# A change to a kernel

A Trainium2 kernel in Tile. Each change is traced through the code before it is run; then its result is given, and at the end why.

## The inputs

From the reference program:

~~~python
D_MODEL = 1024
BATCH = 1
SEQ = 512
DEPTH = 1
CTX_LEN = 256
GRID_W = 64
EPS = 1e-6
MIX_WIDTH = D_MODEL
GLA_WIDTH = MIX_WIDTH // 2
DIFF_WIDTH = MIX_WIDTH - GLA_WIDTH
GLA_HEADS = 4
GLA_DV = GLA_WIDTH // GLA_HEADS
GLA_DK = GLA_DV // 2
GLA_QK = GLA_HEADS * GLA_DK
GLA_GATE_RANK = 16
GLA_GATE_NORM = 16.0
GLA_CHUNK = 64
DIFF_HEADS = 4
DIFF_DV = DIFF_WIDTH // DIFF_HEADS
DIFF_DH = DIFF_DV // 2
ROPE_BASE = 10000.0
ROPE_AXIS_DIM = DIFF_DH // 2
Q_BLOCK = 128
FFN_HIDDEN = ((8 * D_MODEL // 3 + 255) // 256) * 256
IN_SIZES = (GLA_QK, GLA_QK, GLA_WIDTH, GLA_WIDTH, 2 * GLA_GATE_RANK, DIFF_WIDTH, DIFF_WIDTH, DIFF_WIDTH)
W_IN_COLS = sum(IN_SIZES)
CHUNK = 64
D_FF = 2816
A_HEADS = 8
A_HEAD_DIM = 64
A_Q_W = A_HEADS * A_HEAD_DIM
IDX_HEADS = 8
IDX_DIM = 64
TOPK_MAX = 256
B_HEADS = 8
QK_NOPE = 64
QK_ROPE = 32
V_DIM = 64
Q_LORA = 384
KV_LORA = 256
B_V_W = B_HEADS * V_DIM
ROPE_THETA = 10000.0
NUM_BUCKETS = 32
MAX_DISTANCE = 128
IN_COLS = sum(IN_SIZES_2)
def setup_inputs(seed=0):
    out = dict(first_inputs(seed))
    for name, value in second_inputs(seed + 1).items():
        if name != "x":
            out[name + "_2"] = value
    return out
def setup_inputs(seed=0):
    import zlib
    import numpy as np
    out = dict(_drawn_inputs(seed))
    spreads = {}
    factors = {'b_mod': 3.929,
     'norm1_g': 8.0,
     'gla_gate_bias': 8.0,
     'gla_norm_g': 8.0,
     'diff_q_norm_g': 8.0,
     'diff_k_norm_g': 8.0,
     'diff_lambda_q': 8.0,
     'diff_lambda_k': 8.0,
     'diff_norm_g': 36.022,
     'norm2_g': 8.0,
     'b_ada_2': 4.072,
     'g_ffn1_2': 8.0,
     'g_mix_2': 7.828,
     'g_cq_2': 8.0,
     'w_uq_2': 3.414,
     'g_ckv_2': 8.0,
     'w_uk_2': 3.861,
     'rel_bias_2': 20.722,
     'g_ffn2_2': 7.447}
    for name, (base, spread) in spreads.items():
        noise = np.random.default_rng([zlib.crc32(name.encode()), seed]).standard_normal(out[name].shape)
        drawn = base * np.exp(spread * noise) if base else spread * noise
        out[name] = __import__('jax').numpy.asarray(drawn.astype(out[name].dtype))
    for name, factor in factors.items():
        out[name] = (out[name] * factor).astype(out[name].dtype)
    return out
~~~

## The kernel

This version passes the check below. Parts that the changes do not touch are left out, as marked.

~~~python
from contextlib import ExitStack
from itertools import islice
import numpy as np
import concourse.bass as bass
import concourse.tile as tile
from concourse import mybir
from concourse._compat import with_exitstack
F32 = mybir.dt.float32
F32R = mybir.dt.float32r
BF16 = mybir.dt.bfloat16
I32 = mybir.dt.int32
U8 = mybir.dt.uint8
# ... lines 13 to 16 left out
NCX = 256
KD = 8
EPS = 1e-6
# ... lines 20 to 45 left out
    row, col = (t // 64).astype(np.float32), (t % 64).astype(np.float32)
    inv = (np.float32(10000.0) ** (-np.arange(16, dtype=np.float32) / np.float32(16))).astype(np.float32)
# ... lines 48 to 92 left out
def pack(inp):
# ... lines 94 to 97 left out
    sm = {}
# ... lines 99 to 101 left out
        sm[a] = _feat(g[b][0])
# ... lines 103 to 111 left out
    order, _ = _bucket_steps()
# ... lines 113 to 119 left out
    sm["rb_prev"] = np.tile(rp, (4, 1))
    out["smalls"] = np.ascontiguousarray(np.concatenate([sm[n].reshape(128, w) for n, w in _SMALLS], axis=1))
    cst = _constants()
    out["const_a"] = np.ascontiguousarray(np.concatenate([cst[n] for n in _CONST_A], axis=1))
    out["const_rope"] = np.ascontiguousarray(np.concatenate([cst["cos"], cst["sin"]], axis=1))
    out["const_gla"] = np.ascontiguousarray(np.concatenate([cst["levels"]], axis=1))
    out["const_seg"] = cst["seg"]
# ... lines 127 to 134 stand in the diff
    out["w_fm"] = _rows(np.concatenate([gk, gq, gr], axis=1), 8)
    out["w_gd"] = np.ascontiguousarray(np.tile(gd.reshape(8, 128, 32).transpose(1, 0, 2), (1, 1, 4))).reshape(128, 1024)
    def tokw(v, per):
        kt, n = v.shape[0] // 128, v.shape[1]
# ... lines 139 to 142 left out
    up = g["gla_gate_up"][0].reshape(2, 16, 2, 128)
# ... lines 144 to 165 left out
    out["w_oa"] = _rows(g["w_o_a_2"][0], 4)
    out["w_ob"] = _rows(g["w_o_b_2"][0], 4)
    out["w_out2"] = _rows(g["w_out_2"][0], 8)
    return out
@with_exitstack
def kernel_body(ctx: ExitStack, tc: tile.TileContext, A: dict, out: bass.AP, dbg=None):
    nc = tc.nc
    V, SC, PE, GP = nc.vector, nc.scalar, nc.tensor, nc.gpsimd
    const = ctx.enter_context(tc.tile_pool(name="const", bufs=1))
    sp = ctx.enter_context(tc.tile_pool(name="s", bufs=1))
    sq_p = ctx.enter_context(tc.tile_pool(name="sq", bufs=5))
    wr = ctx.enter_context(tc.tile_pool(name="wr", bufs=3))
    wh = ctx.enter_context(tc.tile_pool(name="wh", bufs=8))
    wl = ctx.enter_context(tc.tile_pool(name="wl", bufs=8))
    dram = ctx.enter_context(tc.tile_pool(name="dram", bufs=1, space=bass.MemoryType.DRAM))
    tiny = ctx.enter_context(tc.tile_pool(name="tiny", bufs=10))
    ps_p = ctx.enter_context(tc.tile_pool(name="ps", bufs=1, space=bass.MemoryType.PSUM))
    def S(name, dt=F32):
        return sp.tile([128, 1024], dt, tag="a", name=name, bufs=NA)
    def E(name, dt=F32):
        return sp.tile([128, 1024], dt, tag="e", name=name, bufs=NE)
    def D(name, dt=F32):
        return sp.tile([128, 1024], dt, tag="d", name=name, bufs=ND)
    def SQ(name):
        return sq_p.tile([128, 256], F32, tag="sq", name=name)
    def T(name, n=4, dt=F32):
        t = tiny.tile([128, 16], dt, tag="t", name=name)
        return t[:, :n]
# ... lines 194 to 196 left out
    def G(name="g"):
        return ps_p.tile([128, 512], F32, tag="g", name=name, bufs=PG)
    def B(name="a"):
        return ps_p.tile([128, 512], F32, tag="b", name=name, bufs=PB)
    def C(name="c"):
        return ps_p.tile([128, 512], F32, tag="c", name=name, bufs=PC)
    def see(name, ap):
# ... lines 204 to 220 stand in the diff
        o += w
    xs = []
    def x_tiles(src, queue):
        xs[:] = [D(f"x{i}") for i in range(4)]
        for i in range(4):
# ... lines 226 to 235 stand in the diff
    SC.activation(csil, c3, AF.Silu)
    modx = const.tile([128, 48], F32, name="modx")
    modc = const.tile([128, 16], F32, name="modc")
    mod2 = const.tile([128, 72], F32, name="mod2")
    def mod_raw(src):
        raw = wr.tile([128, 1024], F32, tag="raw", name="raw")
        nc.sync.dma_start(out=raw, in_=src)
        return raw
    def mod_close(ps, dst, bias):
# ... lines 245 to 247 left out
        r = T("modr", 8)
        V.tensor_reduce(r, q8(t), axis=AX.X, op=ALU.add)
        V.tensor_tensor(dst, r, bias, op=ALU.add)
    def mod_mm(p, lhsT, src, first, last):
# ... lines 252 to 258 stand in the diff
            c = csil[:, ci * 8 + k:ci * 8 + k + 1]
            if pool:
                SC.activation(raw if k else acc, raw, AF.Copy, scale=c)
                if k:
                    GP.tensor_tensor(acc, acc, raw, op=ALU.add)
            elif k == 0:
# ... lines 265 to 270 stand in the diff
        mod_close(p[:, :256], dst, bias)
    class Pieces:
        def __init__(self, tiles, width):
            self.tiles, self.width = tiles, width
# ... lines 275 to 278 left out
    def split_w(raw, n, eng=None):
        hi = wh.tile([128, 512], F32R, tag="hi", name="hi")
        lo = wl.tile([128, 512], F32R, tag="lo", name="lo")
# ... lines 282 to 290 stand in the diff
        PE.matmul(ps, lhsT=whi, rhs=xh, start=first, stop=False)
        PE.matmul(ps, lhsT=whi, rhs=xl, start=False, stop=False)
        PE.matmul(ps, lhsT=wlo, rhs=xh, start=False, stop=last)
    def mul(w, kt, ps, f, ks=None):
        hi, lo = w
        for k in ks or range(kt):
            c = slice(k * 128, k * 128 + 128)
            xh, xl = f(k)
            mm3(ps, hi[:, c], lo[:, c], xh, xl, k == 0, k == kt - 1)
    def half(f, hf):
        return lambda k: tuple(a[:, hf * 256:hf * 256 + 256] for a in f(k))
    def proj(src, kt, jobs, eng=None):
        w = load_w(src, kt * 128, eng)
        for ps, f in jobs:
            mul(w, kt, ps, f)
    def proj_halves(srcs, kt, outs, f):
        ws = [load_w(s, kt * 128) for s in srcs]
        for hf in range(2):
            for k in range(kt):
                c = slice(k * 128, k * 128 + 128)
# ... lines 311 to 318 stand in the diff
                xh, xl = f(k)
                hi, lo = us[k // per]
                c = slice((k % per) * n, (k % per) * n + n)
# ... lines 322 to 328 stand in the diff
            for _ in g:
                pass
    def chain(*gens):
        for g in gens:
            yield from g
    def step(g, n):
        for _ in islice(g, n):
            pass
    def pipeline(units, fill=None, n=0):
        live, units = [], iter(units)
        while True:
            for u in list(live):
                if next(u, StopIteration) is StopIteration:
                    live.remove(u)
            u = next(units, None)
            if u is not None:
                next(u)
                live.append(u)
            elif not live:
                return
            if fill is not None:
                step(fill, n)
# ... lines 351 to 356 stand in the diff
        for _ in range(3):
            V.scalar_tensor_tensor(t, y, -0.5, y, op0=ALU.mult, op1=ALU.mult)
# ... lines 359 to 379 stand in the diff
        pr = C("nbc")
        PE.matmul(pr[:, :256], lhsT=ones, rhs=dg, start=True, stop=True)
        return pr[:, :256]
    def modulated(ks, src, r, gs, sh, dst):
        for k in ks:
            hi, lo, *t = dst(k)
            t = t[0] if t else SQ("mt")
            V.scalar_tensor_tensor(t, src(k), gs[:, k:k + 1], r, op0=ALU.mult, op1=ALU.mult)
            SC.activation(hi, t, AF.Identity, bias=sh[:, k:k + 1])
            V.scalar_tensor_tensor(lo, t, sh[:, k:k + 1], hi.bitcast(F32), op0=ALU.add, op1=ALU.subtract)
    def gains(g, scale, name):
        t = const.tile([128, 8], F32, name=name)
        V.scalar_tensor_tensor(t, scale, 1.0, g, op0=ALU.add, op1=ALU.mult)
        return t
    def pair(t):
        return t[:, 0:512], t[:, 512:1024]
    def xh_(hf):
# ... lines 397 to 407 stand in the diff
        x = xk(m) if hf is None else xh_(hf)(m)
        V.scalar_tensor_tensor(x, ps, gate[:, m:m + 1], x, op0=ALU.mult, op1=ALU.add)
    def out_gemm(srcs, kt, f2, gate, after, halves=False, fill=0, last=None):
        if not halves:
            ms = range(4 if after is not None else KD)
            two = [(load_w(srcs[m], kt * 128), G("dn")) for m in range(2)]
            for ks in (range(kt - 1), range(kt - 1, kt)):
                for w, ps in two:
                    mul(w, kt, ps, f2(None), ks)
            for m in ms:
# ... lines 418 to 424 stand in the diff
                add_out(ps, m, gate)
                if m > 1:
                    for _ in range(fill):
                        bg()
        else:
            ws = [load_w(srcs[m], kt * 128) for m in range(4)]
            pss = [B("dn") for _ in range(4)]
            for hf in range(2):
                for m in range(4):
                    mul(ws[m], kt, pss[m][:, hf * 256:hf * 256 + 256], f2(hf))
            for m in range(4):
                add_out(pss[m], m, gate)
# ... lines 437 to 448 stand in the diff
    def bg():
        while background:
            try:
                next(background[0])
                return
            except StopIteration:
# ... lines 455 to 461 stand in the diff
                V.tensor_tensor(dsh, sh[:, 4:8], sh[:, 0:4], op=ALU.subtract)
                misc_.append(dsh)
# ... lines 464 to 470 stand in the diff
                return hi[:, c], lo[:, c], tt[k // 4, hf][:, c]
            modulated(range(KD), xh_(hf), r, misc_[0], sh, dst)
# ... lines 473 to 497 left out
    def ffn(name, h, gate, after, fill=1, before=None):
        N, f, combine = h
        src = lambda i, x: A[name + "_in"][i][:, x * 1024:x * 1024 + 1024]
        def prep(i):
            a, b, n = S("wga"), S("wup"), S("wsum")
            nc.sync.dma_start(out=b, in_=src(i, 1))
            nc.sync.dma_start(out=a, in_=src(i, 0))
            q0, q1 = slice(0, 512), slice(512, 1024)
# ... lines 506 to 515 stand in the diff
            for k in range(4):
                cw, cx = slice(k * 128, k * 128 + 128), slice(k * 256, k * 256 + 256)
                mm3(ps, hi[:, cw], lo[:, cw], xh[:, cx], xl[:, cx], k == 0, k == 3)
# ... lines 519 to 542 left out
        def close(u, g_, up):
            V.tensor_tensor(u[:, 0:512], g_, up, op=ALU.mult)
            hd = D("hid", F32R)
# ... lines 546 to 552 stand in the diff
        hid, gi = [], 0
        for pgt, pup in ps:
            u = E("u")
            SC.activation(u[:, 0:512], pgt, AF.Silu)
            hid.append(close(u, u[:, 0:512], pup))
        for i in range(2, NHID):
# ... lines 559 to 567 left out
            if i + 1 == k0 + n:
                out_gemm(A[f"{name}_out{gi}"], n, by_half(lambda k: pair(hid[k])), gate, after if i + 1 == NHID else None,
                         fill=fill, last=more)
                hid, gi = [], gi + 1
    gs_c = const.tile([128, 8], F32, name="gs_c")
    gs_1 = const.tile([128, 8], F32, name="gs_1")
    hx = [D(f"hx{k}", F32R) for k in range(KD)]
    hcp = [D(f"hc{k}", F32R) for k in range(4)]
    hx_k = lambda k: pair(hx[k])
# ... lines 577 to 622 stand in the diff
    nbias = const.tile([128, 4], F32, name="nbias")
    V.tensor_scalar(nbias, sm["gate_bias"], -1.0, None, op0=ALU.mult)
    ga = [S(f"ga{i}") for i in range(3)]
    gu = [S(f"gu{i}") for i in range(3)]
    for n, a in ((512, 0), (256, 512)):
        pss = [B("gt") for _ in range(4)]
        for zi, ps in enumerate(pss):
            r = slice(32 * zi, 32 * zi + 32)
            PE.matmul(ps[:, :n], lhsT=gup[r], rhs=gdn[r, a:a + n], start=True, stop=True, tile_position=(32 * zi, 0))
        for zi, ps in enumerate(pss):
            ti, c0 = (2, zi * 256) if a else (zi // 2, (zi % 2) * 512)
            SC.activation(gu[ti][:, c0:c0 + n], ps[:, :n], AF.Identity, scale=-1.0, bias=nbias[:, zi:zi + 1])
    for t, u in zip(ga, gu):
        V.tensor_scalar(t, u, 30.0, None, op0=ALU.min)
# ... lines 637 to 639 left out
        SC.activation(t, t, AF.Ln, bias=1.0)
    for t, u in zip(ga, gu):
        V.tensor_tensor(u, u, t, op=ALU.max)
    cf, eb, cec = S("cf"), S("eb"), S("cec")
    tb = const.tile([128, 8], F32, name="tb")
    for p in range(2):
        c = slice(p * 512, p * 512 + 512)
        V.tensor_tensor_scan(cf[:, c], seg[:, 0:512], gu[0][:, c], 0.0, op0=ALU.mult, op1=ALU.add)
        V.tensor_tensor_scan(eb[:, c], seg[:, 0:512], gu[1][:, c], 0.0, op0=ALU.mult, op1=ALU.add)
        for z in range(2):
            c = slice(z * 512 + p * 256, z * 512 + p * 256 + 256)
            V.tensor_tensor_scan(cec[:, c], seg[:, 512:768], gu[2][:, c], 0.0, op0=ALU.mult, op1=ALU.add)
    V.tensor_copy(tb, c4(eb)[:, :, 127])
    V.tensor_tensor(eb, eb, gu[1], op=ALU.subtract)
    V.tensor_tensor(cec[:, 512:1024], cec[:, 512:1024], gu[2][:, 512:1024], op=ALU.subtract)
# ... lines 655 to 668 stand in the diff
            return lambda k: tuple(a[:, t * 128:t * 128 + 128] for a in hc_k(k))
        return lambda k: tuple(a[:, (t - 2) * 128:(t - 2) * 128 + 128] for a in hx_k(k))
    def tok_store(dst):
        def put(t):
            return lambda ps: SC.copy(dst[t // 2][:, (t % 2) * 512:(t % 2) * 512 + 512], ps)
        return [(tok_k(t), put(t)) for t in range(6)]
    gv = [S(f"gv{i}") for i in range(3)]
# ... lines 676 to 681 left out
    st = []
    def state(srcs, prev, a, dst):
        kk = S("ktok")
        ps = B("kT")
        i = 0
        for k_ap, _ in srcs:
# ... lines 688 to 691 left out
        ps = B("st")
# ... lines 693 to 723 left out
        V.tensor_tensor(c4(kx[0]), cl_b, c4(cf), op=ALU.subtract)
        SC.activation(kx[0], kx[0], AF.Exp, scale=-1.0 / 16)
        SC.activation(kx[1], eb, AF.Exp, scale=-1.0 / 16)
# ... lines 727 to 786 left out
        SC.activation(qf, cf, AF.Exp, scale=-1.0 / 16)
        V.tensor_tensor(qf, qf, gq, op=ALU.mult)
        V.tensor_tensor(c4(qb), tb_b, c4(eb), op=ALU.subtract)
        SC.activation(qb, qb, AF.Exp, scale=-1.0 / 16)
        V.tensor_tensor(qb, qb, gq, op=ALU.mult)
# ... lines 792 to 835 left out
    def normed(ps, which, t, scale2, dst_=None):
# ... lines 837 to 859 left out
        GP.tensor_tensor(g8(a2), g8(a), y.unsqueeze(2).to_broadcast([128, 8, 64]), op=ALU.mult)
        return a2
    def flip(a):
        pt = B("dnT")
        for hd in range(4):
            PE.transpose(pt[:, hd * 128:hd * 128 + 128], a[:, hd * 128:hd * 128 + 128], ident)
        return pt
    rows = lambda c: (slice(64 * c, 64 * c + 64), slice(64 - 64 * c, 128 - 64 * c))
# ... lines 868 to 882 stand in the diff
        def go(ps):
            if t % 2 == 0:
                qn.append(D("qn"))
            normed(ps, 0, t, 0.125, qn_t(t - 2))
        return go
    def stack_q(qt):
        pt = flip(qn_t(qt))
# ... lines 890 to 896 left out
    dv = [D(f"dv{i}") for i in range(3)]
    dvt = lambda t: dv[t // 2][:, (t % 2) * 512:(t % 2) * 512 + 512]
    qn = []
    gr = []
    def gr_proj():
# ... lines 902 to 914 stand in the diff
    emit(fill)
    fill = proj_tok(A["w_dk"], KD, 2, 512, [(tok_k(t), put_k(t)) for t in range(6)])
# ... lines 917 to 927 stand in the diff
            ts[q // 2][x] = D("mx", F32R)
        return ts[q // 2][x].rearrange("p (h i) -> p h i", h=4)[:, :, (q % 2) * 128:(q % 2) * 128 + 128]
    Qs, po_, fac_ = {}, {}, {}
    def unit(qt, hd):
        if hd == 0:
# ... lines 933 to 939 stand in the diff
        for c in range(2):
            for i in range(3):
                d = sx[c][:, i * 256:i * 256 + 256] if i < 2 else sc[:, c * 256:c * 256 + 256]
                for x, r in enumerate((slice(0, 128), slice(0, 64))):
# ... lines 944 to 951 left out
        es = [E("e0"), E("e1")]
# ... lines 953 to 992 left out
        pt = G("doT")
        for hd in range(4):
            PE.transpose(pt[:, hd * 128:hd * 128 + 128], od[:, hd * 128:hd * 128 + 128], ident)
        SC.activation(tile_of(dmx, qt, 0), c4(pt), AF.Copy, scale=dng[:, 0:1])
        V.scalar_tensor_tensor(tile_of(dmx, qt, 1), c4(pt), dng[:, 0:1], tile_of(dmx, qt, 0).bitcast(F32), op0=ALU.mult, op1=ALU.subtract)
    def merge():
        for t in gr:
            th = S("grt")
            SC.activation(th, t, AF.Tanh, scale=0.5)
            V.scalar_tensor_tensor(t, th, 1.0, t, op0=ALU.add, op1=ALU.mult)
        yield
        for ch in range(4):
            pt = G("gT")
            for hd in range(4):
                o = (hd % 2) * 512 + (ch % 2) * 256 + (hd // 2) * 128
                PE.transpose(pt[:, hd * 128:hd * 128 + 128], ogn[ch // 2][:, o:o + 128], ident)
            t = S("gm_")
            for i in range(2):
                V.scalar_tensor_tensor(c4(t[:, i * 256:i * 256 + 256]), c4(pt[:, i * 256:i * 256 + 256]), dng[:, 1:2],
# ... lines 1012 to 1018 stand in the diff
            ts = gmx if k < 4 else dmx
            return tuple(ts[hf][x][:, (k % 4) * 256:(k % 4) * 256 + 256] for x in range(2))
# ... lines 1021 to 1054 left out
        SC.activation(cb, cb, AF.Sin, scale=-1.0, bias=hpi)
# ... lines 1056 to 1082 left out
        pj, thr = rel[:, 512:1024], rel[:, 128:256]
# ... lines 1084 to 1103 left out
    h, go = norm_f(sm["norm2_g"], modx[:, 32:40], modx[:, 24:32], "gs_2")
# ... lines 1105 to 1107 left out
    h_, go = norm_f(sm["g_ffn1"], mod2[:, 8:16], mod2[:, 0:8], "gs_3")
# ... lines 1109 to 1111 left out
    h2_k, go = norm_x(sm["g_mix"], mod2[:, 32:40], mod2[:, 24:32], "gs_4")
# ... lines 1113 to 1125 left out
        SC.activation(hi_ap, ps, AF.Copy, scale=scale)
        V.scalar_tensor_tensor(lo_ap, ps, scale, hi_ap.bitcast(F32), op0=ALU.mult, op1=ALU.subtract)
# ... lines 1128 to 1136 left out
    ps = G()
# ... lines 1138 to 1140 left out
    ps = G()
    proj(A["w2"][5], KD, [(ps, h2_k)])
    SC.copy(misc[:, 0:512], ps)
    pt = C("mT")
# ... lines 1145 to 1161 left out
        for qt in range(1, 4):
# ... lines 1163 to 1179 left out
        for qt in range(1, 4):
# ... lines 1181 to 1190 left out
        ps = C("rt")
        PE.matmul(ps, lhsT=cs["perm"], rhs=src, start=True, stop=True)
# ... lines 1193 to 1199 left out
        kt, nb = n // 128, 512 // n
        us = [load_w(src[u], per * n, None, n * (512 // n)) for u in range(KD // per)]
        v, parts = T("lss", 4), []
        sq = E("lsq")
# ... lines 1204 to 1234 left out
        ps = G("lp")
        for hf in range(2):
# ... lines 1237 to 1263 left out
        kp = E("kp")
        rotate(misc[:, 0:512], slice(64, 96), kp[64:96, 0:512])
        for hd in range(8):
# ... lines 1267 to 1287 left out
        ps = G()
# ... lines 1289 to 1292 left out
    def gates():
        for m in range(KD):
            sigs[m] = S("sig")
            for z in range(2):
                ps = G("gl")
                proj(A["w2"][11 + 8 * z + m], KD, [(ps, h2_k)], GP if m < 4 else None)
                SC.activation(sigs[m][:, z * 512:z * 512 + 512], ps, AF.Tanh, scale=0.5)
# ... lines 1300 to 1306 stand in the diff
    def softmax(ps, e, pool):
        mx = M("mx")
        V.tensor_reduce(mx[:, 0:1], ps, axis=AX.X, op=ALU.max, negate=True)
        SC.activation(e, ps, AF.Exp, bias=mx[:, 0:1], accum_out=mx[:, 2:3])
        V.reciprocal(mx[:, 3:4], mx[:, 2:3])
        if pool:
            GP.tensor_tensor(e, e, mx[:, 3:4].to_broadcast([128, e.shape[1]]), op=ALU.mult)
        else:
            V.tensor_scalar(e, e, mx[:, 3:4], None, op0=ALU.mult)
    bo = {}
    def unit_b(hp, qt):
        nk = 128 * (qt + 1)
        ps = [B("bs") for _ in range(2)]
# ... lines 1320 to 1325 left out
        es = [E("be") for _ in range(2)]
# ... lines 1327 to 1338 left out
        for j in range(qt + 1):
            for e_ in range(2):
                hd = 2 * hp + e_
                PE.matmul(po[64 * e_:64 * e_ + 64, qt * 128:qt * 128 + 128],
                          lhsT=vb[j // 2][:, (j % 2) * 512 + hd * 64:(j % 2) * 512 + hd * 64 + 64],
                          rhs=es[e_][:, 512 + j * 128:640 + j * 128], start=j == 0, stop=j == qt,
                          tile_position=(0, 64 * e_))
        if qt == 3:
            split(ob[hp][:, 0:512], ob[hp][:, 512:1024], po)
    see("ob", ob[0].bitcast(F32))
    emit(qap)
    def mix_fill():
        some = islice(gate, 6)
        for i in range(19):
            step(pick, 2)
# ... lines 1354 to 1356 left out
    fill = mix_fill()
    pipeline([unit_b(hp, qt) for hp in range(4) for qt in range(4)], fill, 1)
    emit(pick)
    ka = kas[0]
    pj, thr = tabs["rel"][:, 512:1024], tabs["rel"][:, 128:256]
    oa = [[D(f"oa{i}{x}", F32R) for x in range(2)] for i in range(2)]
    ao = {}
    def unit_a(qt, g0):
        nk = 128 * (qt + 1)
        nf = max(nk, 256)
        ps = [B("as") for _ in range(2)]
        for x_ in range(2):
# ... lines 1369 to 1372 left out
            PE.matmul(ps[x_][:, :nk], lhsT=sel[:, g * 128:g * 128 + 128], rhs=mn(qt)[:, :nk], start=False, stop=False)
            stp = S("stp", F32).bitcast(BF16)
# ... lines 1375 to 1381 stand in the diff
                              tile_position=(0, 32 * s_))
# ... lines 1383 to 1389 stand in the diff
            for j in range(qt + 1):
                PE.transpose(pt[:, j * 128:j * 128 + 128], e[:, j * 128:j * 128 + 128], ident)
            SC.copy(e[:, 512:512 + nk], pt[:, :nk])
# ... lines 1393 to 1404 left out
        for x in range(2):
            for e_ in range(2):
                r_in, r_out = slice(64 * x, 64 * x + 64), slice(64 * e_, 64 * e_ + 64)
                q0 = (qt % 2) * 128 + x * 64
# ... lines 1409 to 1415 stand in the diff
    for m in range(KD):
        while m not in sigs or len(sigs) < min(m + 2, KD):
            step(gate, 2)
# ... lines 1419 to 1422 left out
        for hf in range(2):
# ... lines 1424 to 1428 left out
        V.tensor_tensor(u[:, 0:512], u[:, 0:512], u[:, 512:1024], op=ALU.add)
        split(y[m][:, 0:512], y[m][:, 512:1024], u[:, 0:512])
# ... lines 1431 to 1442 stand in the diff
    from concourse.bass_utils import run_bass_kernel_spmd
    arrays = {f"in_{k}_dram": v for k, v in pack(inputs).items()}
# ... lines 1445 to 1452 left out
~~~

## The check

Each version is built for the chip and then run in the instruction-level simulator with its race detector on. The run must end, and the outputs must be finite and agree with the reference within bounds. A version can fail by a data race, a semaphore race, a deadlock, NaN or inf, wrong values, a read of memory that it has not written, or a refusal by the build. The simulator fills memory that was never written with NaN and refuses most reads of bytes that still belong to an earlier tile. Tile gives a tile its slot at its first write; tiles of one tag take their slots in the order in which the code first writes them, while other ready work may be reordered; a deadlock over slots is found when the kernel is built.

## Change 1, to the kernel above

~~~diff
--- before.py
+++ after.py
@@ -127,8 +127,8 @@
     out["const_chunk"] = np.ascontiguousarray(np.concatenate([cst["chunkrow"], cst["chunkkey"]], axis=1))
     out["pos"] = g["positions_2"].reshape(1, NT)
     out["w_mod"] = _modw(g["w_mod"][0][:, 2048:])
-    w = g["w_mod"][0][:, :2048].reshape(8, 128, 2, 2, 512)
-    out["w_mod0"] = np.ascontiguousarray(w.transpose(3, 0, 1, 2, 4)).reshape(2, 8, 128, 1024)
+    w = g["w_mod"][0][:, :2048].reshape(4, 2, 128, 2, 4, 256)
+    out["w_mod0"] = np.ascontiguousarray(w.transpose(4, 0, 2, 1, 3, 5)).reshape(4, 4, 128, 1024)
     out["w_ada"] = _modw(g["w_ada_2"][0])
     w = g["w_in"][0]
     gq, gk, gv, gr, gd, dq, dk, dv = np.split(w, np.cumsum([256, 256, 512, 512, 32, 512, 512])[:7], axis=1)
@@ -204,17 +204,16 @@
         if dbg is not None and name in dbg:
             nc.sync.dma_start(out=dbg[name], in_=ap)
     c3 = const.tile([128, 24], F32, name="c3")
-    nc.scalar.dma_start(out=c3, in_=A["c3"])
+    nc.sync.dma_start(out=c3, in_=A["c3"])
     widths = {"ident": 128, "perm": 128, "dmask": 32, "freq": 16, "steps": 1, "q4mask": 32}
     ca = const.tile([128, sum(widths.values())], F32, name="ca")
-    nc.scalar.dma_start(out=ca, in_=A["const_a"])
+    nc.sync.dma_start(out=ca, in_=A["const_a"])
     cs, o = {}, 0
     for n in _CONST_A:
         cs[n] = ca[:, o:o + widths[n]]
         o += widths[n]
     ident = cs["ident"]
     smalls = const.tile([128, sum(w for _, w in _SMALLS)], F32, name="smalls")
-    nc.scalar.dma_start(out=smalls, in_=A["smalls"])
     sm, o = {}, 0
     for n, w in _SMALLS:
         sm[n] = smalls[:, o:o + w]
@@ -226,10 +225,17 @@
             queue.dma_start(out=xs[i], in_=src[:, 2 * i:2 * i + 2, :])
     def xk(k):
         return xs[k // 2][:, (k % 2) * 512:(k % 2) * 512 + 512]
+    wm = {}
+    def load_mod0(q):
+        for kp in range(4):
+            wm[q, kp] = S("wm")
+            nc.sync.dma_start(out=wm[q, kp], in_=A["w_mod0"][q, kp])
+    load_mod0(0)
+    nc.sync.dma_start(out=smalls, in_=A["smalls"])
     cT = [S(f"cT{i}") for i in range(2)]
     for i in range(2):
-        nc.scalar.dma_start(out=cT[i], in_=A["ctxT"][:, 4 * i:4 * i + 4, :])
-    x_tiles(A["xT"], nc.scalar)
+        nc.sync.dma_start(out=cT[i], in_=A["ctxT"][:, 4 * i:4 * i + 4, :])
+    x_tiles(A["xT"], nc.sync)
     ones = const.tile([128, 128], F32, name="ones")
     V.memset(ones, 1.0)
     csil = const.tile([128, 24], F32, name="csil")
@@ -252,7 +258,7 @@
         for g in range(4):
             PE.matmul(p[32 * g:32 * g + 32, :256], lhsT=lhsT, rhs=src[:, 256 * g:256 * g + 256],
                       start=first, stop=last, tile_position=(0, 32 * g))
-    def mod_vec(src, ci, dst, bias, pool=False):
+    def mod_vec(src, ci, dst, bias, pool=False, late=0):
         acc = D("macc")
         for k in range(KD):
             raw = mod_raw(src[k])
@@ -265,6 +271,8 @@
                 V.tensor_scalar(acc, raw, c, None, op0=ALU.mult)
             else:
                 V.scalar_tensor_tensor(acc, raw, c, acc, op0=ALU.mult, op1=ALU.add)
+            yield
+        for _ in range(late):
             yield
         p = C("modp")
         mod_mm(p, ones[:, :32], acc, True, True)
@@ -282,9 +290,12 @@
         SC.copy(hi[:, :n], raw)
         (eng or V).tensor_tensor(lo[:, :n], raw, hi[:, :n].bitcast(F32), op=ALU.subtract)
         return hi, lo
-    def load_w(src, n, eng=None, width=512):
+    def load_raw(src, n):
         raw = wr.tile([128, 1024], F32, tag="raw", name="raw")
         nc.sync.dma_start(out=raw[:, :n], in_=src)
+        return raw
+    def load_w(src, n, eng=None, width=512, raw=None):
+        raw = load_raw(src, n) if raw is None else raw
         ts = [split_w(raw[:, o:min(o + width, n)], min(width, n - o), eng) for o in range(0, n, width)]
         return tuple(Pieces(t, width) for t in zip(*ts))
     def mm3(ps, whi, wlo, xh, xl, first, last):
@@ -311,8 +322,9 @@
                 xh, xl = f(hf)(k)
                 for (hi, lo), ps in zip(ws, outs):
                     mm3(ps[:, hf * 256:hf * 256 + 256], hi[:, c], lo[:, c], xh, xl, k == 0, k == kt - 1)
-    def proj_tok(src, kt, per, n, toks):
-        us = [load_w(src[u], per * n) for u in range(kt // per)]
+    lates = []
+    def proj_tok(src, kt, per, n, toks, raw=None):
+        us = [load_w(src[u], per * n, GP if u == 3 else None, 512, None if u else raw) for u in range(kt // per)]
         for f, evac in toks:
             ps = G("ptok")
             for k in range(kt):
@@ -322,7 +334,11 @@
                 PE.matmul(ps[:, :n], lhsT=xh, rhs=hi[:, c], start=k == 0, stop=False)
                 PE.matmul(ps[:, :n], lhsT=xh, rhs=lo[:, c], start=False, stop=False)
                 PE.matmul(ps[:, :n], lhsT=xl, rhs=hi[:, c], start=False, stop=k == kt - 1)
-            evac(ps[:, :n])
+            late = evac(ps[:, :n])
+            if callable(late):
+                lates.append(late)
+            if len(lates) > (2 if callable(late) else 0):
+                lates.pop(0)()
             yield
     def emit(*gens):
         for g in gens:
@@ -351,6 +367,16 @@
     def split(dst_hi, dst_lo, src):
         SC.copy(dst_hi, src)
         V.tensor_tensor(dst_lo, src, dst_hi.bitcast(F32), op=ALU.subtract)
+    def rsq_cols(s, n, inv):
+        h, y, t = T("rsh", n), T("rsy", n), T("rst", n)
+        V.tensor_scalar(h, s, 0.5 * inv, 0.5 * EPS, op0=ALU.mult, op1=ALU.add)
+        V.tensor_scalar(y.bitcast(I32), h.bitcast(I32), -0.5, 1593268703.0 - 2147483648.0, op0=ALU.mult, op1=ALU.add)
+        for _ in range(3):
+            for i in range(n):
+                c = slice(i, i + 1)
+                V.scalar_tensor_tensor(t[:, c], y[:, c], h[:, c], y[:, c], op0=ALU.mult, op1=ALU.mult)
+            V.scalar_tensor_tensor(y, t, 1.5, y, op0=ALU.subtract, op1=ALU.mult)
+        return y
     def rsq(v, n):
         y, t = T("rsy", n), T("rst", n)
         V.tensor_scalar(y.bitcast(I32), v.bitcast(I32), -0.5, 1597463007.0, op0=ALU.mult, op1=ALU.add)
@@ -359,21 +385,16 @@
             V.tensor_tensor(t, t, v, op=ALU.mult)
             V.scalar_tensor_tensor(y, t, 1.5, y, op0=ALU.add, op1=ALU.mult)
         return y
-    def norm_factor(src, name):
-        acc = SQ("nacc")
-        for k in range(KD):
-            if k == 0:
-                SC.activation(acc, src(k), AF.Square)
-            else:
-                sq = SQ("nsq")
-                SC.activation(sq, src(k), AF.Square)
-                V.tensor_tensor(acc, acc, sq, op=ALU.add)
+    def add_square(acc, hf, k):
+        t = SQ("nsq") if k else acc
+        SC.activation(t, xh_(hf)(k), AF.Square)
+        if k:
+            V.tensor_tensor(acc, acc, t, op=ALU.add)
+    def norm_factor(acc):
         ps = C("nps")
         for t in range(2):
             PE.matmul(ps[:, t:t + 1], lhsT=acc[:, t * 128:t * 128 + 128], rhs=ones[:, 0:1], start=True, stop=True)
-        v = T("nv", 2)
-        V.tensor_scalar(v, ps[:, 0:2], 1.0 / 1024, EPS, op0=ALU.mult, op1=ALU.add)
-        y = rsq(v, 2)
+        y = rsq_cols(ps[:, 0:2], 2, 1.0 / 1024)
         dg = SQ("ndg")
         V.tensor_tensor(dg.rearrange("p (t i) -> p t i", t=2), ident.unsqueeze(1).to_broadcast([128, 2, 128]),
                         y.unsqueeze(2).to_broadcast([128, 2, 128]), op=ALU.mult)
@@ -397,11 +418,11 @@
         return lambda k: xk(k)[:, hf * 256:hf * 256 + 256]
     def norm_x(g, scale, sh, name):
         h, gs = [], []
-        def go(hf):
+        def go(hf, acc):
             if not h:
                 gs.append(gains(g, scale, name))
                 h.extend(D(f"h{k}", F32R) for k in range(KD))
-            r = norm_factor(xh_(hf), f"r{hf}")
+            r = norm_factor(acc)
             modulated(range(KD), xh_(hf), r, gs[0], sh, half(lambda k: pair(h[k]), hf))
         return (lambda k: pair(h[k])), go
     def add_out(ps, m, gate, hf=None):
@@ -418,7 +439,7 @@
                 if m < 2:
                     ps = two[m][1]
                 else:
-                    ps, w = G("dn"), load_w(srcs[m], kt * 128)
+                    ps, w = B("dn"), load_w(srcs[m], kt * 128)
                     if m == KD - 1 and last is not None:
                         last()
                     mul(w, kt, ps, f2(None))
@@ -437,12 +458,17 @@
         if after is not None:
             ms = range(4, KD)
             ws = [load_w(srcs[m], kt * 128) for m in ms]
+            accs = [SQ("nacc") for _ in range(2)]
+            for m in range(4):
+                for hf in range(2):
+                    add_square(accs[hf], hf, m)
             for hf in range(2):
                 for m, w in zip(ms, ws):
                     ps = B("dn")
                     mul(w, kt, ps[:, :256], f2(hf))
                     add_out(ps[:, :256], m, gate, hf)
-                after(hf)
+                    add_square(accs[hf], hf, m)
+                after(hf, accs[hf])
     def by_half(f):
         return lambda hf: f if hf is None else half(f, hf)
     background = []
@@ -455,7 +481,7 @@
                 background.pop(0)
     def norm_f(g, scale, sh, name):
         N, tt, misc_ = {}, {}, []
-        def go(hf):
+        def go(hf, acc):
             if not misc_:
                 misc_.append(gains(g, scale, name))
                 dsh = const.tile([128, 4], F32, name=name + "d")
@@ -464,7 +490,7 @@
             for kh in range(2):
                 tt[kh, hf] = S(f"tt{kh}{hf}")
                 N[kh, hf] = [D(f"hq{kh}{hf}", F32R) for _ in range(2)]
-            r = norm_factor(xh_(hf), f"r{hf}")
+            r = norm_factor(acc)
             def dst(k):
                 c = slice((k % 4) * 256, (k % 4) * 256 + 256)
                 hi, lo = N[k // 4, hf]
@@ -506,10 +532,11 @@
             GP.tensor_tensor(n[:, q0], b[:, q0], b[:, q1], op=ALU.add)
             GP.tensor_tensor(n[:, q1], n[:, q0], a[:, q0], op=ALU.subtract)
             GP.tensor_tensor(b[:, q0], a[:, q0], b[:, q0], op=ALU.subtract)
-            w = {x: split_w(t, 512) for x, t in (("a11", a[:, q0]), ("a12", a[:, q1]))}
+            eng = lambda x: GP if i == 2 and x in ('s3', 's4', 'a22') else None
+            w = {x: split_w(t, 512, eng(x)) for x, t in (("a11", a[:, q0]), ("a12", a[:, q1]))}
             GP.tensor_tensor(a[:, q0], a[:, q1], n[:, q1], op=ALU.subtract)
             for x, t in (("s1", n[:, q0]), ("s2", n[:, q1]), ("s3", b[:, q0]), ("s4", a[:, q0]), ("a22", b[:, q1])):
-                w[x] = split_w(t, 512)
+                w[x] = split_w(t, 512, eng(x))
             return w
         def part(ps, w, key):
             (hi, lo), (xh, xl) = w, N[key]
@@ -546,7 +573,7 @@
             SC.copy(hd[:, 0:512], u[:, 0:512])
             GP.tensor_tensor(hd[:, 512:1024], u[:, 0:512], hd[:, 0:512].bitcast(F32), op=ALU.subtract)
             return hd
-        ps = [(G("gate"), B("up")) for _ in range(2)]
+        ps = [(B("gate"), B("up")) for _ in range(2)]
         proj_halves([src(i, x) for i in range(2) for x in range(2)], KD, [p for q in ps for p in q], f)
         ws = {2: prep(2)}
         combine()
@@ -577,46 +604,97 @@
     def hc_k(k):
         b = (k % 2) * 512
         return hcp[k // 2][:, b:b + 256], hcp[k // 2][:, b + 256:b + 512]
-    ctx_k = lambda k: cT[k // 4][:, (k % 4) * 256:(k % 4) * 256 + 256]
-    fsb = []
-    for src in (ctx_k, xh_(0), xh_(1)):
-        t = SQ("fac")
-        V.tensor_copy(t, norm_factor(src, "r"))
-        fsb.append(t)
-    for hq in range(2):
+    def squares(ts, width, names):
+        a = names[0]
+        for i, t in enumerate(ts):
+            d = names[i] if i < len(names) else names[1 + (i - 1) % (len(names) - 1)]
+            SC.activation(d, t, AF.Square)
+            if i:
+                V.tensor_tensor(a, a, d, op=ALU.add)
+        w = 512
+        while w >= width:
+            V.tensor_tensor(a[:, 0:w], a[:, 0:w], a[:, w:2 * w], op=ALU.add)
+            w //= 2
+        return a
+    def rms(a, n, bank):
+        ps = G("nps")
+        for t in range(n):
+            PE.matmul(ps[:, t:t + 1], lhsT=a[:, t * 128:t * 128 + 128], rhs=ones[:, 0:1], start=True, stop=True)
+        y = rsq_cols(ps[:, 0:n], n, 1.0 / 1024)
+        dg = S("ndg")[:, 0:n * 128]
+        V.tensor_tensor(dg.rearrange("p (t i) -> p t i", t=n), ident.unsqueeze(1).to_broadcast([128, n, 128]),
+                        y.unsqueeze(2).to_broadcast([128, n, 128]), op=ALU.mult)
+        pr = bank("nbc")[:, 0:n * 128]
+        PE.matmul(pr, lhsT=ones, rhs=dg, start=True, stop=True)
+        return pr
+    def mod0(q):
         pm = G("modp")
         for k in range(KD):
-            raw = mod_raw(A["w_mod0"][hq, k])
             for g in range(4):
-                PE.matmul(pm[32 * g:32 * g + 2, 0:256], lhsT=csil[:, k:16:8], rhs=raw[:, g * 256:g * 256 + 256],
+                o = (k % 2) * 512 + g * 128
+                PE.matmul(pm[32 * g:32 * g + 2, 0:128], lhsT=csil[:, k:16:8], rhs=wm[q, k // 2][:, o:o + 128],
                           start=k == 0, stop=k == KD - 1, tile_position=(0, 32 * g))
-        row = S("mrow")
+        row = SQ("mrow")
         for g in range(4):
-            (SC.copy if g % 2 else V.tensor_copy)(row[0:2, g * 256:g * 256 + 256], pm[32 * g:32 * g + 2, 0:256])
-        pt = B("mrT")
-        for i in range(8):
-            PE.transpose(pt[:, 2 * i:2 * i + 2], row[0:2, i * 128:i * 128 + 128], ident[0:2, 0:2])
-        q4 = slice(hq * 4, hq * 4 + 4)
-        v2 = lambda t: t.rearrange("p (v q) -> p v q", q=8)[:, :, q4]
-        p4 = pt[:, 0:16].rearrange("p (v q c) -> p c v q", v=2, c=2)
-        for ci, m in ((1, modc), (0, modx[:, 0:16])):
+            (SC.copy if g % 2 else V.tensor_copy)(row[32 * g:32 * g + 2, 0:128], pm[32 * g:32 * g + 2, 0:128])
+        return row
+    def mod0_gs(q, row):
+        pt = G("mrT")
+        for i in range(4):
+            r = slice(32 * i, 32 * i + 2)
+            PE.transpose(pt[:, 2 * i:2 * i + 2], row[r, 0:128], ident[r, 32 * i:32 * i + 2])
+        q2 = slice(q * 2, q * 2 + 2)
+        v2 = lambda t: t.rearrange("p (v q) -> p v q", q=8)[:, :, q2]
+        p4 = pt[:, 0:8].rearrange("p (v q c) -> p c v q", v=2, c=2)
+        for ci, m, gs in ((0, modx[:, 0:16], gs_1), (1, modc, gs_c)):
             V.tensor_tensor(v2(m[:, 0:16]), p4[:, ci], v2(sm["b_mod"][:, 0:16]), op=ALU.add)
-        for gs, m in ((gs_c, modc), (gs_1, modx)):
-            V.scalar_tensor_tensor(gs[:, q4], m[:, 8 + hq * 4:12 + hq * 4], 1.0, sm["norm1_g"][:, q4], op0=ALU.add, op1=ALU.mult)
-        ks = range(hq * 4, hq * 4 + 4)
-        modulated(ks, ctx_k, fsb[0], gs_c, modc, hc_k)
-        for hf in range(2):
-            modulated(ks, xh_(hf), fsb[1 + hf], gs_1, modx, half(hx_k, hf))
+            V.scalar_tensor_tensor(gs[:, q2], m[:, 8 + q * 2:10 + q * 2], 1.0, sm["norm1_g"][:, q2], op0=ALU.add, op1=ALU.mult)
+    def first_norm(k):
+        for t, r, gs, m, (hi, lo), eng in ((xk(k), pr, gs_1, modx, hx_k(k), V),
+                                           (cT[k // 4][:, (k % 4) * 256:(k % 4) * 256 + 256], rc, gs_c, modc, hc_k(k), GP)):
+            eng.scalar_tensor_tensor(t, t, gs[:, k:k + 1], r, op0=ALU.mult, op1=ALU.mult)
+            SC.activation(hi, t, AF.Identity, bias=m[:, k:k + 1])
+            V.scalar_tensor_tensor(lo, t, m[:, k:k + 1], hi.bitcast(F32), op0=ALU.add, op1=ALU.subtract)
+    def first_products(q, js):
+        for m, ps, f in js:
+            mul(first_w[m], KD, ps, f, range(q * 2, q * 2 + 2))
+    row = mod0(0)
+    mod0_gs(0, row)
+    prc = rms(squares(cT, 256, [S("sqc") for _ in range(2)]), 2, C)
+    pr = rms(squares(xs, 512, [E("sq0") for _ in range(4)]), 4, C)
+    rc = SQ("rc")
+    SC.copy(rc, prc)
+    first_w = []
+    for src in (A["w_gd"], A["w_fm"][0], A["w_fm"][1]):
+        first_w.append(E("fw"))
+        nc.sync.dma_start(out=first_w[-1], in_=src)
+    load_mod0(1)
+    first_w = [load_w(None, 1024, e, raw=raw) for e, raw in zip((GP, V, GP), first_w)]
+    fx = [B() for _ in range(3)]
+    fc = [C() for _ in range(2)]
+    jobs = [(0, fx[0], hx_k), (0, fc[0][:, :NCX], hc_k), (1, fx[1], hx_k), (1, fc[1][:, :NCX], hc_k), (2, fx[2], hx_k)]
+    for q in range(4):
+        if q < 2:
+            load_mod0(q + 2)
+        for k in range(q * 2, q * 2 + 2):
+            first_norm(k)
+        if q < 3:
+            row = mod0(q + 1)
+        if q == 2:
+            gq_w = [wr.tile([128, 1024], F32, tag="raw", name="raw") for _ in range(3)]
+            for t, src in zip(gq_w, (A["w_fm"][2], A["w_fm"][3], A["w_gv"][0])):
+                V.tensor_copy(t[0:1, 0:1], row[0:1, 0:1])
+                nc.sync.dma_start(out=t, in_=src)
+        first_products(q, jobs[:3])
+        if q < 3:
+            mod0_gs(q + 1, row)
+        first_products(q, jobs[3:])
     gup = S("gup")[:, 0:128]
     nc.scalar.dma_start(out=gup, in_=A["gate_up"])
     c4 = lambda t: t.rearrange("p (c i) -> p c i", i=128)
     gdn = S("gdn")
-    w = load_w(A["w_gd"], 1024)
-    psx, psc = G(), G()
-    mul(w, KD, psc[:, :NCX], hc_k)
-    mul(w, KD, psx, hx_k)
-    SC.copy(gdn[:, 512:768], psc[:, :NCX])
-    SC.copy(gdn[:, 0:512], psx)
+    SC.copy(gdn[:, 0:512], fx[0])
+    SC.copy(gdn[:, 512:768], fc[0][:, :NCX])
     seg = S("seg")
     nc.scalar.dma_start(out=seg[:, 0:512], in_=A["const_seg"])
     V.memset(seg[:, 512:768], 1.0)
@@ -655,14 +733,14 @@
     see("cf", cf)
     see("eb", eb)
     gq, gk, gkc = S("gq"), S("gk"), S("gkc")
+    pc = G()
+    mul(first_w[2], KD, pc[:, :NCX], hc_k)
+    for m, ps in enumerate((fc[1], pc)):
+        V.tensor_copy(gk[:, m * 512:m * 512 + 512], fx[1 + m])
+        V.tensor_copy(gkc[:, m * 256:m * 256 + 256], ps[:, :NCX])
     for m in range(2):
-        ps, pc = G(), G()
-        proj(A["w_fm"][m], KD, [(pc[:, :NCX], hc_k), (ps, hx_k)])
-        SC.copy(gkc[:, m * 256:m * 256 + 256], pc[:, :NCX])
-        SC.copy(gk[:, m * 512:m * 512 + 512], ps)
-    for m in range(2):
-        ps = G()
-        proj(A["w_fm"][2 + m], KD, [(ps, hx_k)])
+        ps = B()
+        mul(load_w(None, 1024, raw=gq_w[m]), KD, ps, hx_k)
         SC.activation(gq[:, m * 512:m * 512 + 512], ps, AF.Copy, scale=0.125)
     def tok_k(t):
         if t < 2:
@@ -868,15 +946,18 @@
     K2 = [{}, {}]
     def put_k(t):
         def go(ps):
-            pt = flip(normed(ps, 1, t, 1.0))
-            i = 2 if t < 2 else (t - 2) // 2
-            for c in range(2):
-                r = rows(c)[0]
-                if t % 2 == 0:
-                    K2[c][i] = D(f"k2{c}{i}", F32R)
-                d = K2[c][i].rearrange("p (h k) -> p h k", h=4)[:, :, (t % 2) * 128:(t % 2) * 128 + 128]
-                SC.copy(d[0:64], c4(pt[r]))
-                V.tensor_tensor(d[64:128], c4(pt[r]), d[0:64].bitcast(F32), op=ALU.subtract)
+            a = normed(ps, 1, t, 1.0)
+            def late():
+                pt = flip(a)
+                i = 2 if t < 2 else (t - 2) // 2
+                for c in range(2):
+                    r = rows(c)[0]
+                    if t % 2 == 0:
+                        K2[c][i] = D(f"k2{c}{i}", F32R)
+                    d = K2[c][i].rearrange("p (h k) -> p h k", h=4)[:, :, (t % 2) * 128:(t % 2) * 128 + 128]
+                    SC.copy(d[0:64], c4(pt[r]))
+                    V.tensor_tensor(d[64:128], c4(pt[r]), d[0:64].bitcast(F32), op=ALU.subtract)
+            return late
         return go
     qn_t = lambda qt: qn[qt // 2][:, (qt % 2) * 512:(qt % 2) * 512 + 512]
     def put_q(t):
@@ -902,13 +983,13 @@
         gr.extend(S(f"gr{i}") for i in range(2))
         for m in range(4):
             ps = G()
-            proj(A["w_fm"][4 + m], KD, [(ps, hx_k)])
+            proj(A["w_fm"][4 + m], KD, [(ps, hx_k)], GP)
             SC.copy(gr[m // 2][:, (m % 2) * 512:(m % 2) * 512 + 512], ps)
             yield
     def mod_1(v, pool=False):
-        return mod_vec(A["w_mod"][v], 0, modx[:, 16 + 8 * v:24 + 8 * v], sm["b_mod"][:, 16 + 8 * v:24 + 8 * v], pool)
+        return mod_vec(A["w_mod"][v], 0, modx[:, 16 + 8 * v:24 + 8 * v], sm["b_mod"][:, 16 + 8 * v:24 + 8 * v], pool, 1)
     mods = chain(*(mod_1(v, True) for v in range(4)))
-    fill = chain(proj_tok(A["w_gv"], KD, 2, 512, tok_store(gv)), proj_tok(A["w_dv"], KD, 2, 512, tok_store(dv)))
+    fill = chain(proj_tok(A["w_gv"], KD, 2, 512, tok_store(gv), gq_w[2]), proj_tok(A["w_dv"], KD, 2, 512, tok_store(dv)))
     for _ in levels():
         step(fill, 2)
         step(mods, 3)
@@ -917,11 +998,13 @@
     for _ in states():
         step(fill, 1)
         step(mods, 1)
-    emit(fill, mods)
-    fill = chain(proj_tok(A["w_dq"], KD, 2, 512, [(tok_k(t), put_q(t)) for t in range(2, 6)]), gr_proj())
+    emit(fill)
+    grp = gr_proj()
+    fill = chain(proj_tok(A["w_dq"], KD, 2, 512, [(tok_k(t), put_q(t)) for t in range(2, 6)]), islice(grp, 1))
     for _ in outputs():
         step(fill, 2)
-    emit(fill)
+        step(mods, 1)
+    emit(fill, mods)
     gmx, dmx = [{}, {}], [{}, {}]
     def tile_of(ts, q, x):
         if x not in ts[q // 2]:
@@ -933,7 +1016,7 @@
             if qt == 0:
                 Qs[0] = stack_q(0)
             fac_[qt] = tiny.tile([128, 16], F32, tag="f", name="dfac", bufs=2)
-        if hd == 2 and qt < 3:
+        if hd == 1 and qt < 3:
             Qs[qt + 1] = stack_q(qt + 1)
         Q2, fac = Qs[qt], fac_[qt]
         sx, sc = [B("sx0"), B("sx1")], C("sc")
@@ -1012,7 +1095,7 @@
                                        gr[i].rearrange("p (h i) -> p h i", h=2)[:, :, ch * 128:ch * 128 + 128], op0=ALU.mult, op1=ALU.mult)
             split(tile_of(gmx, ch, 0), tile_of(gmx, ch, 1), c4(t[:, 0:512]))
             yield
-    pipeline([unit(qt, hd) for qt in range(4) for hd in range(4)], merge(), 1)
+    pipeline([unit(qt, hd) for qt in range(4) for hd in range(4)], chain(grp, merge()), 1)
     x_tiles(A["xT"], nc.scalar)
     def mk(hf):
         def f(k):
@@ -1300,7 +1383,7 @@
                 yield
     pick, qap, gate = select(), qa_proj(), gates()
     for i, _ in enumerate(latents()):
-        step(pick, 2)
+        step(pick, 1)
         if i >= 8:
             step(qap, 1)
     ob = [D(f"ob{i}", F32R) for i in range(4)]
@@ -1375,7 +1458,7 @@
             st = lambda s_: stp[:, s_ * 512:s_ * 512 + nk]
             for s_ in range(4):
                 gi = qt * 32 + g * 4 + s_
-                V.tensor_scalar(st(s_), pj[:, :nk], thr[:, gi:gi + 1], None, op0=ALU.is_ge)
+                (GP if s_ == 3 else V).tensor_scalar(st(s_), pj[:, :nk], thr[:, gi:gi + 1], None, op0=ALU.is_ge)
             for i in range(3):
                 for s_ in range(4):
                     PE.matmul(ps[x_][32 * s_:32 * s_ + 32, :nk], lhsT=co[:, i, :], rhs=st(s_), start=False, stop=i == 2,
@@ -1383,7 +1466,7 @@
         yield
         es = [E("ae") for _ in range(2)]
         for x_ in range(2):
-            softmax(ps[x_][:, :nk], es[x_][:, :nk], True)
+            softmax(ps[x_][:, :nk], es[x_][:, :nk], x_ == 0)
         yield
         for e in es:
             pt = C("aT")
@@ -1409,7 +1492,12 @@
                 dh, dl_ = (oa[qt // 2][y].rearrange("p (m q) -> p m q", m=4)[r_out, :, q0:q0 + 64] for y in range(2))
                 SC.copy(dh, ov[r_in, e_])
                 V.tensor_tensor(dl_, ov[r_in, e_], dh.bitcast(F32), op=ALU.subtract)
-    pipeline([unit_a(qt, g0) for qt in range(4) for g0 in range(4)], islice(gate, 4), 1)
+    def spread(n, gap):
+        for i in range(99):
+            if i % gap == 0 and i // gap < n:
+                step(gate, 1)
+            yield
+    pipeline([unit_a(qt, g0) for qt in range(4) for g0 in range(4)], spread(4, 4), 1)
     see("oa", oa[0][0].bitcast(F32))
     y = [S(f"y{i}", F32R) for i in range(KD)]
     oa_h = lambda hf: (lambda k: tuple(oa[hf][x][:, k * 256:k * 256 + 256] for x in range(2)))
@@ -1431,12 +1519,20 @@
     x_tiles(spill, nc.scalar)
     h, go = norm_f(sm["g_ffn2"], mod2[:, 56:64], mod2[:, 48:56], "gs_5")
     out_gemm(A["w_out2"], KD, by_half(lambda k: pair(y[k])), gt2, go)
-    def final(hf):
-        r = norm_factor(xh_(hf), "rf")
+    def final(hf, acc):
+        ts = [D("yo") for _ in range(2)]
         for k in range(KD):
-            t = SQ("yo")
-            V.scalar_tensor_tensor(t, xh_(hf)(k), sm["g_final"][:, k:k + 1], r, op0=ALU.mult, op1=ALU.mult)
-            nc.sync.dma_start(out=out[k][:, hf * 256:hf * 256 + 256], in_=t)
+            SC.activation(ts[k // 4][:, (k % 4) * 256:(k % 4) * 256 + 256], xh_(hf)(k), AF.Copy, scale=sm["g_final"][:, k:k + 1])
+        r = norm_factor(acc)
+        rs = SQ("rs")
+        SC.copy(rs, r)
+        for j in range(4):
+            c = slice((j % 2) * 512, (j % 2) * 512 + 512)
+            t = ts[j // 2][:, c].rearrange("p (k i) -> p k i", i=256)
+            pool = hf == 0 or j == 3
+            (GP if pool else V).tensor_tensor(t, t, (rs if pool else r).unsqueeze(1).to_broadcast([128, 2, 256]), op=ALU.mult)
+            (nc.scalar if hf and pool else nc.sync).dma_start(
+                out=out[2 * j:2 * j + 2][:, :, hf * 256:hf * 256 + 256].rearrange("k p i -> p k i"), in_=t)
     ffn("f2", h, gt3, final)
 def kernel(**inputs):
     import concourse.bacc as bacc
~~~

### Trace

1. The hunks in order.
 - `pack`: `w_mod0` becomes [4,4,128,1024].
 - Start: constants, `smalls`, `cT` and `xT` load on the sync queue; `load_mod0(0)` writes four `S("wm")`.
 - `mod_vec`: gains `late`.
 - `load_raw`, and `load_w(raw=)`.
 - `proj_tok`: gains `lates`, a GP split for u=3, and `raw`.
 - `rsq_cols`, `add_square`, `norm_factor(acc)`; `go(hf, acc)` in both norms.
 - `out_gemm`: tag "b" for m≥2, two `nacc` tiles of tag "sq".
 - `prep`: some splits on GP. FFN gate moves from G to B.
 - First norm rewritten: `squares`, `rms`, `mod0`, `mod0_gs`, `first_norm`, `first_products`; 3 B banks, C banks, G banks, three preloaded `raw` slots.
 - `gk`/`gq` evacuation, `put_k` late part, `grp` spread, `stack_q` at hd 1, `pick` pace.
 - `unit_a`: GP compare and softmax split; `spread`; `final` on D tiles with GP.

2. Is the packing right? `reshape(4,2,128,2,4,256)` is (kp,k2,p,v,q,c). The transpose gives (q,kp,p,k2,v,c), so a row holds `k2*512 + v*256 + c`. `o = (k % 2) * 512 + g * 128` then picks v=g//2 and half g%2. For q=1, g=3, k=5 this is kp=2, offset 896: v=1, feature chunk 2·1+1=3. Correct.

3. `rsq_cols`: h=v/2 has bits lower by 2^23, so the magic drops by 2^22: 1597463007−4194304=1593268703. Subtracting 2^31 sets the sign bit, so the start is −p. Each `(t-1.5)*y` flips the sign, and three flips end positive. The fixed point is h·y²=0.5, which is 1/sqrt(v). The input `ps[:, 0:n]` is a single PSUM operand. Correct.

4. `squares`: `cT` has 2 tiles of 4×256, with folds at w=512 and 256; `xs` has 4 tiles of 2×512, with one fold at 512. Both leave per-token sums. `rms` makes 2 or 4 columns and a broadcast of 256 or 512, at most one bank. The sums are right.

5. `mod0`: `pm[32 * g:32 * g + 2, 0:128]` with `tile_position=(0, 32 * g)`. These are four column tiles in four quadrants with one row tile. The Trainium skill's PSUM page permits different column tiles in one bank, and each quadrant has its own `first_mm` clearing. Rows 32g..32g+1 of `row` are then written before use. This closes.

6. `mod0_gs(0, row)`: `pt = G("mrT")` is one bank. The loop runs:
 - i=0: `PE.transpose(pt[:, 0:2], row[0:2, 0:128], ident[0:2, 0:2])`
 - i=1: `pt[:, 2:4]`, input partitions 32:34
 - i=2: `pt[:, 4:6]`, partitions 64:66
 - i=3: `pt[:, 6:8]`, partitions 96:98

 Each identity block is a true 2×2 identity, so the arithmetic is right. Is the bank shared safely? The contraction rows start at 0, 32, 64 and 96 with K=2, so these are four row tiles. All four write partitions 0–127 of the same bank. The tensor engine page ties the tile row to the operand's start partition and lets matmuls of different row groups run concurrently, about 4 ns apart.

7. Does anything order those four? They write disjoint columns, and no instruction of another engine stands between them; the first reader is `V.tensor_tensor(v2(...), p4[:, ci], ...)` after all four. Same-engine PE instructions get queue order only, and the framework's guarantee excludes two TensorE writes from different row tiles into one bank. The Trainium skill's PSUM page says different row tiles may not access one PSUM bank at once, that software must order them, and that a collision is reported at 4 or more columns with silently wrong sums at 1–2. Here there are 2 columns. The removed code read `row[0:2, ...]` for every transpose, a single row tile, so it had no such pair. The unchanged gate product also uses `tile_position=(32 * zi, 0)`, but with `pss = [B("gt") for _ in range(4)]`, one bank per row tile. The new block lacks that separation, so this suspicion stays open as a bank conflict. It recurs for q=0..3.

8. C banks: `pr` is read until `first_norm(7)`, while `fc[0]` and `fc[1]` are first written at q=0. With two C slots `fc[1]` waits for `pr`. Is there a cycle? `first_norm(7)` needs `mod0(3)` and `mod0_gs(3)`, which use G, "sq" and "a" tiles and no product into `fc[1]`. Other ready work may be reordered, so no cycle follows. PC itself is in omitted lines.

9. B banks: `fx[1]`, `fx[2]` live across the `gt` group. `gt0` and `gt1` can be evacuated by `SC.activation` before `gt2` is written, so slots free up. No cycle.

10. Raw slots: `gq_w` takes all three. Two are consumed by the `gq` loads; the third is consumed by `None if u else raw` when `proj_tok(A["w_gv"])` starts, before its u=1 load. The one-element `V.tensor_copy` and the DMA overlap, so the tile history orders them. `wh`/`wl`: three loads hold 6, the first `gq` load makes 8, and the next reuses finished ones.

11. `first_norm`: GP reads `rc`, an SBUF copy; V reads `pr` as its only PSUM input. `x` is overwritten in place and reloaded by `x_tiles(A["xT"], nc.scalar)`. `first_products` covers k=0..7 in pairs, start at 0, stop at 7; `first_w[2]` on the context follows through `pc`. Values hold.

12. `lates`: for t=0..5 two remain (t=4,5). The first two `put_q` trips return None and pop both, before `unit` reads `K2`. `islice(grp, 1)` leaves `grp` alive, and `chain(grp, merge())` finishes `gr` before `merge` reads it.

13. `add_square` runs m=0..3, then 4..7 per half: eight squares each. Two `nacc` tiles leave three "sq" slots for temporaries. Correct.

14. `final`: j=3 covers k=6,7, tile 1, columns 512–1023. GP uses `rs` in SBUF and V uses `r` in PSUM. The output view has matching shape [128,2,256]. `spread(4, 4)` steps the gate at i=0,4,8,12, four as before. GP's `is_ge` operands are in SBUF.

15. Weighing: the algebra, indices and generator order all close. One access stays without a closing line: the four row-tile transposes into the single bank `mrT`, first at q=0 near the start. Their columns are disjoint and only two wide, so a detector may see no overlap; the documented hardware rule is nevertheless broken. The likeliest failure is a PSUM bank conflict between PE writes.

Verdict before the run: it fails with a data race (chance of passing: 42 in 100).

### Result

The version was refused by the build.

~~~text
ValueError: I-300: Engine Pool is invalid for TensorScalarPtr instruction. Must be DVE. A scalar_tensor_tensor runs only on the Vector engine (DVE), and the compiler refuses the program. Use nc.vector.scalar_tensor_tensor
  line 1545, in kernel: kernel_body(tc, aps, out)
  line 680, in kernel_body: first_norm(k)
  line 655, in first_norm: eng.scalar_tensor_tensor(t, t, gs[:, k:k + 1], r, op0=ALU.mult, op1=ALU.mult)
~~~

## Trying a fix

The build refuses a Pool `TensorScalarPtr`, which the message identifies as a `scalar_tensor_tensor`; only DVE may run it. The message places it at lines 680 and 655: `first_norm(k)`, then `eng.scalar_tensor_tensor(t, t, gs[:, k:k + 1], r, ...)`. The change's tuple gives `V` to the `xk(k)` entry and `GP` to the `cT` entry, so the first call, at k=0, builds the V instruction and is refused on the second pass. Step 11 checked the memory of `rc` but not the opcode. A repair that stays on Pool can supply `cT * gs * rc` in place, since `hi` and `lo` both read `t`, with operations that Pool accepts. Two `GP.tensor_tensor` multiplies do so, the gain widened by `to_broadcast` as `softmax` already does. This keeps the intended Pool work, where naming V would undo it. No other printed call puts a `scalar_tensor_tensor` on Pool.

~~~diff
--- before.py
+++ after.py
@@ -653,5 +653,9 @@
         for t, r, gs, m, (hi, lo), eng in ((xk(k), pr, gs_1, modx, hx_k(k), V),
                                            (cT[k // 4][:, (k % 4) * 256:(k % 4) * 256 + 256], rc, gs_c, modc, hc_k(k), GP)):
-            eng.scalar_tensor_tensor(t, t, gs[:, k:k + 1], r, op0=ALU.mult, op1=ALU.mult)
+            if eng is GP:
+                GP.tensor_tensor(t, t, gs[:, k:k + 1].to_broadcast([128, 256]), op=ALU.mult)
+                GP.tensor_tensor(t, t, r, op=ALU.mult)
+            else:
+                V.scalar_tensor_tensor(t, t, gs[:, k:k + 1], r, op0=ALU.mult, op1=ALU.mult)
             SC.activation(hi, t, AF.Identity, bias=m[:, k:k + 1])
             V.scalar_tensor_tensor(lo, t, m[:, k:k + 1], hi.bitcast(F32), op0=ALU.add, op1=ALU.subtract)
~~~

Both multiplies use a form already present on Pool, read only SBUF, and keep the order gain, then factor; no tile is added. The refusal stopped the build early, so later faults may have been hidden: `fc[1]` waiting on `pr`, the three held `raw` slots, the four row tiles in bank `mrT`, and the Pool `tensor_scalar` with `is_ge` in `unit_a`, which may meet a similar engine rule. These leave the outcome close to even. Chance of passing: 52 in 100.

The patched version failed with a data race.

~~~text
PsumBankConflict: PSUM bank conflict (core 0): PE WRITE(mrT_166) and the earlier PE WRITE(mrT_166) both use PSUM bank 1, partitions 0-31, and nothing orders them: the earlier instruction is PE instruction #33 and engine PE is only synchronized with PE instructions through #32. PSUM collision: two Tensor Engine matmuls from different row tiles (stationary operands at SBUF partitions 0 and 32, tiling mode 32x128) write the same PSUM bank quadrant (partitions 0-127 and 0-127) without ordering. The PE array runs different row tiles of one tiling mode concurrently; on trn2 this is NRT error 1004 (PSUM_COLLISION) at 4 or more fp32 columns per matmul and silently wrong sums at 1-2 columns. Order the two with a semaphore wait, or put them on different banks. (neuron-cc's scheduler fences such pairs, in a pass concourse does not run; Tile serializes the accesses to each PSUM bank.)
[cut]
~~~

### A second try, on top of the first

The engine refusal no longer shows; a second fault that it hid now does. PE instruction #33 and a later PE write both write `mrT_166` in bank 1, from row tiles at SBUF partitions 0 and 32, with PE synchronized only through #32. The rest is cut. `mod0_gs` explains it: transposes of `row[r, 0:128]` with `r` starting at 0, 32, 64 and 96 form four row tiles, all into `pt = G("mrT")`, partitions 0-127. Disjoint columns do not separate a bank. The change set this off by leaving each row pair at `row[32 * g:32 * g + 2]`; the old code read `row[0:2]`. A repair has to give one row tile. One full transpose does so and needs no wider tile, but reads all 128 partitions, so `row` is zeroed first. Its columns 32*i and 32*i+1 then hold the pairs. The `gt` products already have separate banks.

~~~diff
--- before.py
+++ after.py
@@ -636,4 +636,5 @@
                           start=k == 0, stop=k == KD - 1, tile_position=(0, 32 * g))
         row = SQ("mrow")
+        V.memset(row[:, 0:128], 0.0)
         for g in range(4):
             (SC.copy if g % 2 else V.tensor_copy)(row[32 * g:32 * g + 2, 0:128], pm[32 * g:32 * g + 2, 0:128])
@@ -641,10 +642,8 @@
     def mod0_gs(q, row):
         pt = G("mrT")
-        for i in range(4):
-            r = slice(32 * i, 32 * i + 2)
-            PE.transpose(pt[:, 2 * i:2 * i + 2], row[r, 0:128], ident[r, 32 * i:32 * i + 2])
+        PE.transpose(pt[:, 0:128], row[:, 0:128], ident)
         q2 = slice(q * 2, q * 2 + 2)
         v2 = lambda t: t.rearrange("p (v q) -> p v q", q=8)[:, :, q2]
-        p4 = pt[:, 0:8].rearrange("p (v q c) -> p c v q", v=2, c=2)
+        p4 = pt[:, 0:128].rearrange("p (v q c) -> p c v q", v=2, c=32)
         for ci, m, gs in ((0, modx[:, 0:16], gs_1), (1, modc, gs_c)):
             V.tensor_tensor(v2(m[:, 0:16]), p4[:, ci], v2(sm["b_mod"][:, 0:16]), op=ALU.add)
~~~

One transpose replaces the four, so no pair of row tiles is left in `mrT`. The view gives index 64*v + 32*q + c, which is the old row group 2*v + q and its vector c, and the zeros keep NaN out. No tile grows and the bank count stays the same. The kernel now builds, so slot deadlocks and engine refusals at build are largely behind it; a race or a wrong value after the first norm remains possible. Chance of passing: 77 in 100.

The patched version passed the check.

The patched version passed, in the simulator and not on a chip. Both cures hold together: the context multiplies stay on Pool as two `tensor_tensor` calls, and one transpose leaves `mrT` no second row tile. One row tile was not the only possible cure, as the second try had it: the message also allows a semaphore wait between the writes or different banks. The price is one more Pool multiply per `k`, a memset per `q` and a full-width transpose; no order beyond need is added. The pass also shows that the build accepts the Pool `is_ge` in `unit_a`, which the first forecast doubted.

## Why change 1 failed

The rule that decides the refusal comes from the message: the opcode fixes the engine, wherever the operands lie. Before the change the context went through `modulated`, which names `V` for this multiply, so Pool was never asked for it.

The run of the first patch showed a second fault of the same change. The Trainium skill's PSUM page forbids different row tiles to write one bank at the same time and leaves their ordering to software. Queue order on the tensor engine does not supply it, and disjoint columns do not help, since the conflict goes by bank and quadrant. The row tile follows from the start partition of the contraction rows in SBUF. The four column-tile products into `pm` share a row tile and write different quadrants, so they stay legal.

On a chip. The build refuses this version, so no program exists and nothing reaches a chip.

The trace in hindsight. Step 11 went wrong. It reached the `first_norm` line and asked only where the operands live: "GP reads `rc`, an SBUF copy; V reads `pr` as its only PSUM input". That Pool accepts the operation was assumed. The printed kernel gave a cue: every other printed `scalar_tensor_tensor` is on `V`, while the printed Pool arithmetic of the old kernel is `tensor_tensor`.

Step 14 checked the Pool `is_ge` by memory alone in the same way. There the operation was accepted: the patched version still holds that line and passed.

Steps 6 and 7 were right about the transposes into `mrT`, and the run of the first patch bore them out. Step 15 drew the right conclusion but doubted that a detector would see an overlap of only two columns. The check goes by bank and quadrant, and it reported the pair. Step 15 was also wrong to count `mrT` as the one access left open, since no step had checked whether Pool accepts the operation in `first_norm`. The verdict of a data race named a real fault, but the build's refusal came first and hid it.

To carry over. When a change moves an instruction to Pool or selects its engine through a variable, check that the engine accepts that very operation before checking operand memory. `scalar_tensor_tensor` must stay on the Vector engine, even with all operands in SBUF. When matmuls or transposes of one tiling mode whose contraction rows start in different 32-partition groups write the same quadrant of one PSUM bank, give each row tile its own bank, order the writes with a wait or an explicit drain, or bring the rows into one row tile.
